# A change to a kernel

A Trainium2 kernel in Tile for eight cores. Each change is traced through the code before it is run; then its result is given, and at the end why.

## The inputs

From the reference program:

~~~python
D_MODEL = 1024
BATCH = 1
SEQ = 1024
DEPTH = 1
D_BRANCH = D_MODEL
N_BRANCH = 3
CONV_K = 31
HGRN_HEAD = 128
HGRN_HEADS = D_BRANCH // HGRN_HEAD
HGRN_CHUNK = 64
FOX_HEAD = 64
FOX_HEADS = D_BRANCH // FOX_HEAD
Q_BLOCK = 128
EPS = 1e-6
SPLIT_SIZES = (D_BRANCH, D_BRANCH, D_BRANCH,
               D_BRANCH, D_BRANCH, D_BRANCH, D_BRANCH,
               D_BRANCH, D_BRANCH, D_BRANCH, D_BRANCH, FOX_HEADS,
               N_BRANCH * D_MODEL)
N_IN = sum(SPLIT_SIZES)
kernel_name = 'hybrid_conv_hgrn2_fox_gated'
_drawn_inputs = setup_float32
def setup_float32(seed: int = 0) -> dict:
    key = jax.random.key(0)
    ks = jax.random.split(key, 15)
    nrm = jax.random.normal
    return {
        'x': nrm(ks[0], (BATCH, SEQ, D_MODEL), jnp.float32),
        'norm_g': 1.0 + 0.02 * nrm(ks[1], (DEPTH, D_MODEL), jnp.float32),
        'w_in': nrm(ks[2], (DEPTH, D_MODEL, N_IN), jnp.float32) * D_MODEL ** -0.5,
        'conv_w': nrm(ks[3], (DEPTH, CONV_K, D_BRANCH), jnp.float32) * CONV_K ** -0.5,
        'conv_b': 0.02 * nrm(ks[4], (DEPTH, D_BRANCH), jnp.float32),
        'conv_ln_g': 1.0 + 0.02 * nrm(ks[5], (DEPTH, D_BRANCH), jnp.float32),
        'conv_ln_b': 0.02 * nrm(ks[6], (DEPTH, D_BRANCH), jnp.float32),
        'hgrn_lb_logits': 0.5 * nrm(ks[7], (DEPTH, D_BRANCH), jnp.float32),
        'hgrn_norm_g': 1.0 + 0.02 * nrm(ks[8], (DEPTH, D_BRANCH), jnp.float32),
        'fox_f_bias': 2.0 + 0.1 * nrm(ks[9], (DEPTH, FOX_HEADS), jnp.float32),
        'fox_qn_g': 1.0 + 0.02 * nrm(ks[10], (DEPTH, FOX_HEAD), jnp.float32),
        'fox_kn_g': 1.0 + 0.02 * nrm(ks[11], (DEPTH, FOX_HEAD), jnp.float32),
        'w_branch': nrm(ks[12], (DEPTH, N_BRANCH, D_BRANCH, D_MODEL), jnp.float32) * D_BRANCH ** -0.5,
        'w_out': nrm(ks[13], (DEPTH, D_MODEL, D_MODEL), jnp.float32) * (0.5 * D_MODEL ** -0.5),
    }
def setup_float32(seed=0):
    import zlib
    import numpy as np
    out = dict(_drawn_inputs(seed))
    spreads = {}
    factors = {'norm_g': 8.0,
     'conv_b': 32.439,
     'conv_ln_g': 48.739,
     'conv_ln_b': 48.325,
     'hgrn_norm_g': 37.629,
     'fox_f_bias': 8.0,
     'fox_qn_g': 8.0,
     'fox_kn_g': 8.0}
    for name, (base, spread) in spreads.items():
        noise = np.random.default_rng([zlib.crc32(name.encode()), seed]).standard_normal(out[name].shape)
        drawn = base * np.exp(spread * noise) if base else spread * noise
        out[name] = __import__('jax').numpy.asarray(drawn.astype(out[name].dtype))
    for name, factor in factors.items():
        out[name] = (out[name] * factor).astype(out[name].dtype)
    return out
def setup_inputs():
    return {k: jnp.asarray(v).astype(jnp.bfloat16) for k, v in setup_float32(0).items()}
~~~

## The kernel

This version passes the check below.

~~~python
import concourse.bass as bass
from concourse import mybir
dt = mybir.dt
AF = mybir.ActivationFunctionType
ALU = mybir.AluOpType
AX = mybir.AxisListType
ET = mybir.EngineType
GROUP = [list(range(8))]
B16 = dt.bfloat16
F32 = dt.float32
ALL = ("core_a", "core_b", "hbm")
OFF = dict(a_val=0, a_glu=1024, a_gate=2048, b_q=3072, b_f=4096, b_i=5120, b_gate=6144,
           c_q=7168, c_k=8192, c_v=9216, c_gate=10240, c_f=11264, merge=11280)
def input_shard_spec():
    return {
        "x": (None, ALL, None),
        "conv_w": (None, None, ALL),
        "conv_b": (None, ALL),
        "conv_ln_g": (None, ALL),
        "conv_ln_b": (None, ALL),
        "hgrn_norm_g": (None, ALL),
        "fox_f_bias": (None, ALL),
    }
def kernel(tc, ins, outs):
    nc = tc.nc
    with tc.sbuf_pool(name="cst", bufs=1) as cst, \
            tc.sbuf_pool(name="wk", bufs=2) as wkp, tc.psum_pool(name="ps", bufs=1) as ps:
        pid = nc.sync.partition_id()
        with tc.manual_schedule(engines={ET.SP}):
            body(tc, nc, ins, outs, pid, cst, wkp, ps)
def body(tc, nc, ins, outs, pid, cst, wkp, ps):
    V, S, G, PE, SY = nc.vector, nc.scalar, nc.gpsimd, nc.tensor, nc.sync
    w_d = ins["w_in"][0]
    wk = w_d.rearrange("(k p) n -> p k n", p=128)
    out = outs[0]
    def mm():
        return ps.tile([128, 512], F32, name="mm", tag="mm", bufs=6)
    def tt():
        return ps.tile([128, 8, 128], B16, name="tt", tag="tt", bufs=2)
    TAGS = dict(yp="w_b_f", yct="w_b_q", ysq="w_c_q", zz="w_b_gate", ya="w_a_glu", A="w_a_val", yb="w_a_gate", yc="w_c_gate",
                KT="w_c_k", Sb="thg", yaT="uph", ybT="k1", ycT="q0", mixT="FP", mix="f", gth="W", junk="sga", h="sgb", E2="wtok")
    for n in ("wm0", "wm1", "wm2", "wb0", "wb1", "wb2", "wo", "full"):
        TAGS[n] = "big"
    def sb(shape, d, name):
        tag = TAGS.get(name, name)
        return cst.tile(shape, d, name=name, tag=tag, bufs=4 if tag == "big" else 1)
    def w4(name, shape=(128, 512)):
        return wkp.tile(list(shape), F32, name=name, tag="w4", bufs=4)
    def w2(name, shape=(128, 512)):
        return wkp.tile(list(shape), B16, name=name, tag="w2", bufs=5)
    xown = sb([128, 1024], B16, "xown")
    SY.dma_start(out=xown[:], in_=ins["x"][0])
    ones = sb([128, 128], B16, "ones")
    G.memset(ones[:], 1.0)
    idm = sb([128, 128], B16, "idm")
    G.affine_select(out=idm[:], in_=ones[:], pattern=[[-1, 128]], compare_op=ALU.is_equal, fill=0.0, base=0, channel_multiplier=1)
    vecs = sb([16, 128], B16, "vecs")
    V.memset(vecs[:], 0.0)
    S.dma_start(out=vecs[0:8], in_=ins["norm_g"].rearrange("a (k d) -> (a k) d", k=8))
    for r, n in enumerate(("conv_ln_g", "conv_ln_b", "hgrn_norm_g")):
        S.dma_start(out=vecs[8 + r:9 + r], in_=ins[n][:, :])
    for c in range(2):
        S.dma_start(out=vecs[11:12, 64 * c:64 * c + 64], in_=ins["fox_qn_g"][:, :])
        S.dma_start(out=vecs[12:13, 64 * c:64 * c + 64], in_=ins["fox_kn_g"][:, :])
    wts = {}
    def load_w(n):
        t = sb([128, 8, 128], B16, "w_" + n)
        SY.dma_start(out=t[:], in_=wk[:, :, bass.ds(pid * 128 + OFF[n], 128)])
        wts[n] = t
    for n in ("a_glu", "a_val", "b_f"):
        load_w(n)
    mhalf = sb([128, 8], F32, "mhalf")
    V.memset(mhalf[:], -0.5)
    epst = sb([128, 2], F32, "epst")
    V.memset(epst[:, 0:1], 1e-6)
    V.memset(epst[:, 1:2], 4e-6)
    ss = sb([128, 4], F32, "ss")
    junk = sb([128, 1024], B16, "junk")
    S.activation(junk[:], xown[:], AF.Square, scale=1.0 / 32, accum_out=ss[:, 0:1])
    V.tensor_scalar(out=ss[:, 1:2], in0=ss[:, 0:1], scalar1=1e-6, scalar2=None, op0=ALU.add)
    G.tensor_tensor(out=ss[:, 2:3], in0=ss[:, 1:2], in1=mhalf[:, 0:1], op=ALU.pow)
    h = sb([128, 1024], B16, "h")
    V.tensor_scalar(out=h[:], in0=xown[:], scalar1=ss[:, 2:3], scalar2=None, op0=ALU.mult)
    vT_ps = tt()
    PE.transpose(vT_ps[:, 0, 0:16], vecs[:], idm[0:16, 0:16])
    vT = sb([128, 16], F32, "vT")
    V.tensor_copy(vT[:], vT_ps[:, 0, 0:16])
    gT = vT[:, 0:8]
    hown = [sb([128, 4, 128], B16, "hown%d" % j) for j in range(2)]
    hT = [sb([128, 8, 4, 128], B16, "hT%d" % j) for j in range(2)]
    for j in range(2):
        p = tt()
        for k in range(4):
            PE.transpose(p[:, k], h[:, 512 * j + 128 * k:512 * j + 128 * k + 128], idm[:])
        V.tensor_tensor(out=hown[j][:], in0=p[:, 0:4], in1=gT[:, 4 * j:4 * j + 4].unsqueeze(2).to_broadcast([128, 4, 128]), op=ALU.mult)
    with tc.collective(replica_groups=GROUP, shared_outs=[hT[0][:], hT[1][:]], sems=2) as cc:
        incs = [cc.remote_dma_broadcast_einops(hT[j][:], hown[j][:], remote_sem=cc.sems[j], repeat="R p k t -> S p R k t") for j in range(2)]
        for j in range(2):
            cc.wait_inc(cc.sems[j], incs[j], acquire=[hT[j][:]])
    load_w("b_q")
    wtok = sb([128, 8, 258], B16, "wtok")
    SY.dma_start(out=wtok[:, :, 0:128], in_=wk[:, :, bass.ds(pid * 128 + OFF["b_i"], 128)])
    SY.dma_start(out=wtok[:, :, 128:256], in_=wk[:, :, bass.ds(pid * 128 + OFF["c_v"], 128)])
    SY.dma_start(out=wtok[:, :, 256:258], in_=wk[:, :, bass.ds(pid * 2 + OFF["c_f"], 2)])
    fb = sb([128, 2], B16, "fb")
    S.dma_start(out=fb[:], in_=ins["fox_f_bias"][:, :].to_broadcast([128, 2]))
    for n in ("c_q", "c_k"):
        load_w(n)
    cwd = sb([128, 4, 4, 32], B16, "cwd")
    V.memset(cwd[:], 0.0)
    cb4 = sb([128, 4], B16, "cb4")
    for q in range(4):
        S.dma_start(out=cwd[32 * q:32 * q + 31, :, q, :], in_=ins["conv_w"][0].rearrange("t (g c) -> t g c", g=4))
        S.dma_start(out=cb4[32 * q:32 * q + 32, :], in_=ins["conv_b"].rearrange("o (g c) -> (o c) g", g=4))
    for n in ("a_gate", "b_gate", "c_gate"):
        load_w(n)
    onef = sb([128, 128], F32, "onef")
    V.memset(onef[:], 1.0)
    trif = sb([128, 128], F32, "trif")
    G.affine_select(out=trif[:], in_=onef[:], pattern=[[1, 128]], compare_op=ALU.is_ge, fill=0.0, base=0, channel_multiplier=-1)
    negm = sb([128, 128], B16, "negm")
    zer = sb([128, 128], B16, "zer")
    V.memset(zer[:], 0.0)
    G.affine_select(out=negm[:], in_=zer[:], pattern=[[-1, 128]], compare_op=ALU.is_ge, fill=-1e30, base=0, channel_multiplier=1)
    b2 = sb([128, 2], B16, "b2")
    V.memset(b2[:], 0.0)
    V.memset(b2[0:64, 0:1], 1.0)
    V.memset(b2[64:128, 1:2], 1.0)
    i64 = sb([128, 64], dt.int16, "i64")
    G.memset(i64[:], 1)
    HS = [2, 4, 8, 16, 32, 64]
    masks = {}
    mE = sb([128, 64], dt.int16, "mE")
    G.affine_select(out=mE[:], in_=i64[:], pattern=[[-2, 64]], compare_op=ALU.is_equal, fill=0.0, base=0, channel_multiplier=1)
    mO = sb([128, 64], dt.int16, "mO")
    G.affine_select(out=mO[:], in_=i64[:], pattern=[[-2, 64]], compare_op=ALU.is_ge, fill=0.0, base=0, channel_multiplier=1)
    G.affine_select(out=mO[:], in_=mO[:], pattern=[[2, 64]], compare_op=ALU.is_ge, fill=0.0, base=1, channel_multiplier=-1)
    for H in HS:
        nb = 64 // H
        m = sb([128, 64], dt.int16, "msk%d" % H)
        mv = m[:].rearrange("p (n h) -> p n h", h=H)
        G.affine_select(out=mv, in_=i64[:].rearrange("p (n h) -> p n h", h=H), pattern=[[-2 * H, nb], [0, H]], compare_op=ALU.is_ge, fill=0.0, base=0, channel_multiplier=1)
        G.affine_select(out=mv, in_=mv, pattern=[[2 * H, nb], [0, H]], compare_op=ALU.is_ge, fill=0.0, base=H - 1, channel_multiplier=-1)
        masks[H] = m
    E = sb([128, 16, 128], B16, "E")
    G.tensor_tensor(out=E[:], in0=idm[:, 0:16].unsqueeze(2).to_broadcast([128, 16, 128]), in1=idm[:, 32:48].unsqueeze(2).to_broadcast([128, 16, 128]), op=ALU.add)
    hg = sb([128, 4], F32, "hg")
    V.tensor_scalar(out=hg[:, 0:2], in0=vT[:, 8:10], scalar1=0.5, scalar2=None, op0=ALU.mult)
    V.tensor_scalar(out=hg[:, 2:3], in0=vT[:, 10:11], scalar1=0.5, scalar2=None, op0=ALU.mult)
    gqk = sb([128, 1], F32, "gqk")
    V.tensor_tensor(out=gqk[:], in0=vT[:, 11:12], in1=vT[:, 12:13], op=ALU.mult)
    V.tensor_scalar(out=gqk[:], in0=gqk[:], scalar1=0.125, scalar2=None, op0=ALU.mult)
    def hrhs(k, hf):
        return hT[k // 4][:, 4 * hf:4 * hf + 4, k % 4, :]
    def proj(n, hf, ev):
        p = mm()
        for k in range(8):
            PE.matmul(p[:], lhsT=wts[n][:, k], rhs=hrhs(k, hf), start=k == 0, stop=k == 7)
        ev(p, slice(512 * hf, 512 * hf + 512), hf)
    uph = sb([128, 4, 256], B16, "uph")
    thg = sb([128, 1024], B16, "thg")
    U = sb([128, 4, 264], B16, "U")
    V.memset(U[:, :, 0:8], 0.0)
    def ev_glu(p, sl, hf):
        S.activation(thg[:, sl], p[:], AF.Tanh, scale=0.5)
    def ev_val(p, sl, hf):
        V.scalar_tensor_tensor(out=uph[:, :, 128 * hf:128 * hf + 128].rearrange("p q u -> p u q"), in0=thg[:, sl].rearrange("p (u q) -> p u q", q=4), scalar=1.0,
                               in1=p[:].rearrange("p (u q) -> p u q", q=4), op0=ALU.add, op1=ALU.mult)
    pgv = [(n, hf, mm()) for n in ("a_glu", "a_val") for hf in range(2)]
    for j in range(2):
        for n, hf, p in pgv:
            for k in range(4 * j, 4 * j + 4):
                PE.matmul(p[:], lhsT=wts[n][:, k], rhs=hrhs(k, hf), start=k == 0, stop=k == 7)
            if j == 1:
                (ev_glu if n == "a_glu" else ev_val)(p, slice(512 * hf, 512 * hf + 512), hf)
    for q in range(4):
        for g in range(4):
            SY.dma_start(out=U[32 * q:32 * q + 32, g, 8:264], in_=uph[32 * g:32 * g + 32, q, :])
    wm, wb = [], []
    def load_big(name, src):
        t = sb([128, 8, 1024], B16, name)
        for k in range(0, 8, 2):
            SY.dma_start(out=t[:, k:k + 2], in_=src[128 * k:128 * k + 256].rearrange("(k p) n -> p k n", p=128))
        return t
    for b in range(3):
        wm.append(load_big("wm%d" % b, w_d[:, OFF["merge"] + 1024 * b:OFF["merge"] + 1024 * b + 1024]))
    wb.append(load_big("wb0", ins["w_branch"][0, 0]))
    f = sb([128, 1024], F32, "f")
    k1 = sb([128, 1024], B16, "k1")
    q0 = sb([128, 1024], B16, "q0")
    Qs = sb([128, 1024], B16, "Qs")
    Ks = sb([128, 1024], B16, "Ks")
    def ev_f(p, sl, hf):
        th = w4("thf")
        S.activation(th[:], p[:], AF.Tanh, scale=0.5)
        V.tensor_scalar(out=f[:, sl], in0=th[:], scalar1=0.5, scalar2=0.5, op0=ALU.mult, op1=ALU.add)
        V.tensor_scalar(out=k1[:, sl], in0=th[:], scalar1=-0.5, scalar2=0.5, op0=ALU.mult, op1=ALU.add)
    def ev_silu2(dst):
        def fn(p, sl, hf):
            th = w2("ths")
            S.activation(th[:], p[:], AF.Tanh, scale=0.5)
            V.scalar_tensor_tensor(out=dst[:, sl], in0=th[:], scalar=1.0, in1=p[:], op0=ALU.add, op1=ALU.mult)
        return fn
    for hf in range(2):
        proj("b_f", hf, ev_f)
    for hf in range(2):
        proj("b_q", hf, ev_silu2(q0))
    sel = sb([128, 36], B16, "sel")
    for q in range(4):
        G.affine_select(out=sel[32 * q:32 * q + 32], in_=ones[32 * q:32 * q + 32, 0:36], pattern=[[1, 36]], compare_op=ALU.is_equal, fill=0.0, base=-30 - q, channel_multiplier=1)
    i32 = sb([128, 32], B16, "i32")
    for q in range(4):
        G.tensor_copy(i32[32 * q:32 * q + 32], idm[32 * q:32 * q + 32, 32 * q:32 * q + 32])
    W = sb([128, 144, 32], B16, "W")
    Tt = sb([128, 144], B16, "Tt")
    def conv_w():
        pT = mm()
        for g in range(4):
            PE.matmul(pT[:, 36 * g:36 * g + 36], lhsT=cwd[:, g].rearrange("p q c -> p (q c)"), rhs=sel[:], start=True, stop=True)
        V.tensor_copy(Tt[:], pT[:, 0:144])
        G.tensor_tensor(out=W[:], in0=Tt[:].unsqueeze(2).to_broadcast([128, 144, 32]), in1=i32[:].unsqueeze(1).to_broadcast([128, 144, 32]), op=ALU.mult)
    vb = sb([128, 8, 128], B16, "vb")
    vc = sb([128, 8, 128], B16, "vc")
    fl = sb([128, 8, 2], F32, "fl")
    def tokv(i):
        p = mm()
        for k in range(8):
            PE.matmul(p[:, 0:258], lhsT=hT[k // 4][:, i, k % 4, :], rhs=wtok[:, k], start=k == 0, stop=k == 7)
        S.activation(vb[:, i], p[:, 0:128], AF.Copy)
        S.activation(vc[:, i], p[:, 128:256], AF.Copy)
        V.tensor_tensor(out=fl[:, i], in0=p[:, 256:258], in1=fb[:], op=ALU.add)
    A = sb([128, 8, 128], B16, "A")
    G.memset(A[:], 0.0)
    q0v = q0[:].rearrange("p (c t two) -> p c t two", c=8, two=2)
    Av = A[:].rearrange("p c (t two) -> p c t two", two=2)
    ksv = Ks[:].rearrange("p (n two) -> p n two", two=2)
    k1v = k1[:].rearrange("p (n two) -> p n two", two=2)
    fv = f[:].rearrange("p (n two) -> p n two", two=2)
    LP = {}
    def lad_even():
        p = mm()
        for c in range(8):
            PE.matmul(p[:, 64 * c:64 * c + 64], lhsT=k1[:, 128 * c:128 * c + 128], rhs=q0v[:, c, :, 0], start=True, stop=True)
        G.tensor_tensor(out=ksv[:, :, 0], in0=k1v[:, :, 0], in1=fv[:, :, 1], op=ALU.mult)
        G.tensor_copy(ksv[:, :, 1], k1v[:, :, 1])
        V.tensor_tensor(out=Qs[:], in0=q0[:], in1=f[:], op=ALU.mult)
        V.copy_predicated(Av[:, :, :, 0], mE[:].unsqueeze(1).to_broadcast([128, 8, 64]), p[:].rearrange("p (c t) -> p c t", c=8))
    def up(H, PL, npl):
        pv2 = PL[:].rearrange("p (n two) -> p n two", two=2)
        n2 = npl // 2
        qv_ = Qs[:].rearrange("p (n two h) -> p n two h", two=2, h=H)
        kv_ = Ks[:].rearrange("p (n two h) -> p n two h", two=2, h=H)
        nPL = sb([128, n2], F32, "PL%d" % (2 * H))
        V.tensor_tensor(out=nPL[:], in0=pv2[:, :, 0], in1=pv2[:, :, 1], op=ALU.mult)
        if H >= 2:
            G.tensor_tensor(out=kv_[:, :, 0, :], in0=kv_[:, :, 0, :], in1=pv2[:, :, 1].unsqueeze(2).to_broadcast([128, n2, H]), op=ALU.mult)
        V.tensor_tensor(out=qv_[:, :, 1, :], in0=qv_[:, :, 1, :], in1=pv2[:, :, 0].unsqueeze(2).to_broadcast([128, n2, H]), op=ALU.mult)
        return nPL, n2
    def lad_odd():
        p = mm()
        for c in range(8):
            PE.matmul(p[:, 64 * c:64 * c + 64], lhsT=Ks[:, 128 * c:128 * c + 128], rhs=q0v[:, c, :, 1], start=True, stop=True)
        LP[2] = up(1, f, 1024)
        V.copy_predicated(Av[:, :, :, 1], mO[:].unsqueeze(1).to_broadcast([128, 8, 64]), p[:].rearrange("p (c t) -> p c t", c=8))
    def lad(H):
        qc = Qs[:].rearrange("p (c n two h) -> p c n two h", c=8, two=2, h=H)
        Ah = A[:].rearrange("p c (n two h) -> p c n two h", two=2, h=H)
        nbk = 64 // H
        p = mm()
        for c in range(8):
            PE.matmul(p[:, 64 * c:64 * c + 64].rearrange("p (n h) -> p n h", h=H), lhsT=Ks[:, 128 * c:128 * c + 128], rhs=qc[:, c, :, 1, :], start=True, stop=True)
        LP[2 * H] = up(H, *LP[H])
        pv = p[:].rearrange("p (c n h) -> p c n h", c=8, h=H)
        mk = masks[H][:].rearrange("p (n h) -> p n h", h=H)
        V.copy_predicated(Ah[:, :, :, 1, :], mk.unsqueeze(1).to_broadcast([128, 8, nbk, H]), pv)
    Qa = [sb([128, 1024], B16, "Qa%d" % hd) for hd in range(2)]
    Ka = [sb([128, 1024], B16, "Ka%d" % hd) for hd in range(2)]
    G.memset(Qa[0][64:128], 1.0)
    G.memset(Qa[1][0:64], 1.0)
    raws = {}
    stq = ps.tile([128, 512], F32, name="mm", tag="mm", bufs=6)
    def ev_qk(a):
        def fn(p, sl, hf):
            raw = wkp.tile([128, 512], F32, name="raw", tag="raw", bufs=4)
            S.activation(raw[:], p[:], AF.Copy)
            sq = w2("sqqk")
            G.tensor_tensor(out=sq[:], in0=raw[:], in1=raw[:], op=ALU.mult)
            raws[a, hf] = raw, sq
        return fn
    def qk_stats(a, hf):
        sq = raws[a, hf][1]
        for i4 in range(4):
            PE.matmul(stq[:, 0:32].rearrange("p (a h i) -> p a h i", a=2, h=2)[:, a, :, 4 * hf + i4], lhsT=sq[:, 128 * i4:128 * i4 + 128], rhs=b2[:], start=True, stop=True)
    la = sb([128, 16], F32, "la")
    lsn = sb([128, 8, 2], F32, "lsn")
    rqk = sb([128, 32], F32, "rqk")
    ST2 = sb([128, 128], B16, "ST2")
    V.memset(ST2[:], 0.0)
    STT2 = sb([128, 128], B16, "STT2")
    def small_logs():
        flf = fl[:].rearrange("p a b -> p (a b)")
        V.scalar_tensor_tensor(out=la[:], in0=flf, scalar=-1.0, in1=flf, op0=ALU.mult, op1=ALU.min)
        S.activation(la[:], la[:], AF.Exp)
        S.activation(la[:], la[:], AF.Ln, bias=1.0)
        S.activation(rqk[:], stq[:, 0:32], AF.Ln, scale=1.0 / 64, bias=epst[:, 0:1])
        S.activation(rqk[:], rqk[:], AF.Exp, scale=-0.5)
        V.tensor_copy(ST2[:, 0:32], rqk[:])
        V.tensor_tensor(out=ST2[:, 32:64], in0=rqk[:], in1=ST2[:, 0:32], op=ALU.subtract)
        V.tensor_scalar(out=lsn[:].rearrange("p a b -> p (a b)"), in0=flf, scalar1=0.0, scalar2=None, op0=ALU.min)
        V.tensor_tensor(out=lsn[:].rearrange("p a b -> p (a b)"), in0=la[:], in1=lsn[:].rearrange("p a b -> p (a b)"), op=ALU.subtract)
    E2l = []
    def mk_E2():
        E2 = sb([128, 2, 8, 128], B16, "E2")
        ida = idm[:, 0:32].rearrange("p (a h i) -> p a h i", a=2, h=2)
        idb = idm[:, 32:64].rearrange("p (a h i) -> p a h i", a=2, h=2)
        for a in range(2):
            for hd in range(2):
                G.tensor_tensor(out=E2[:, a, :, 64 * hd:64 * hd + 64], in0=ida[:, a, hd].unsqueeze(2).to_broadcast([128, 8, 64]),
                                in1=idb[:, a, hd].unsqueeze(2).to_broadcast([128, 8, 64]), op=ALU.add)
        E2l.append(E2)
    def qk_apply_t():
        pS = tt()
        PE.transpose(pS[:, 0], ST2[:], idm[:])
        V.tensor_copy(STT2[:], pS[:, 0])
    def qk_apply(a, hf):
        p = mm()
        for i4 in range(4):
            PE.matmul(p[:, 128 * i4:128 * i4 + 128], lhsT=E2l[0][:, a, 4 * hf + i4], rhs=STT2[:], start=True, stop=True)
        raw = raws[a, hf][0]
        sl = slice(512 * hf, 512 * hf + 512)
        for hd in range(2):
            ps_ = slice(64 * hd, 64 * hd + 64)
            if a == 0:
                V.scalar_tensor_tensor(out=Qa[hd][ps_, sl], in0=raw[ps_], scalar=gqk[ps_], in1=p[ps_], op0=ALU.mult, op1=ALU.mult)
            else:
                V.tensor_tensor(out=Ka[hd][ps_, sl], in0=raw[ps_], in1=p[ps_], op=ALU.mult)
    lex = sb([128, 8, 2], F32, "lex")
    nF = sb([128, 8, 2], F32, "nF")
    FP = sb([128, 8, 128], B16, "FP")
    G.memset(FP[:], 0.0)
    def fcum1():
        V.memset(lex[:, 0], 0.0)
        for i in range(1, 8):
            V.tensor_tensor(out=lex[:, i], in0=lex[:, i - 1], in1=lsn[:, i - 1], op=ALU.add)
        pF = mm()
        PE.matmul(pF[:, 0:16], lhsT=trif[:], rhs=lsn[:].rearrange("p a b -> p (a b)"), start=True, stop=False)
        PE.matmul(pF[:, 0:16], lhsT=onef[:], rhs=lex[:].rearrange("p a b -> p (a b)"), start=False, stop=True)
        V.tensor_copy(nF[:].rearrange("p a b -> p (a b)"), pF[:, 0:16])
        for part in range(3):
            for hd in range(2):
                col = part + (64 if hd == 0 else 0)
                V.tensor_copy(FP[:, :, col], nF[:, :, hd])
                if part < 2:
                    V.tensor_tensor(out=nF[:, :, hd], in0=nF[:, :, hd], in1=FP[:, :, col], op=ALU.subtract)
    def fcum2():
        for hf in range(2):
            p = mm()
            for i in range(4):
                PE.matmul(p[:, 128 * i:128 * i + 128], lhsT=FP[:, 4 * hf + i], rhs=idm[:], start=True, stop=True)
            sl = slice(512 * hf, 512 * hf + 512)
            S.activation(Ka[0][64:128, sl], p[64:128], AF.Copy)
            S.activation(Ka[1][0:64, sl], p[0:64], AF.Copy)
    sg = {n: sb([128, 1024], B16, "sg" + n) for n in "abc"}
    yp = sb([128, 4, 256], B16, "yp")
    yct = sb([128, 4, 256], B16, "yct")
    def conv(gg):
        p = mm()
        for g2 in range(2):
            g = 2 * gg + g2
            for m in range(9):
                PE.matmul(p[:, 256 * g2:256 * g2 + 256], lhsT=W[:, 36 * g + 4 * m:36 * g + 4 * m + 4, :].rearrange("p a c -> p (a c)"),
                          rhs=U[:, g, 8 - m:264 - m], start=m == 0, stop=m == 8)
        for g2 in range(2):
            g = 2 * gg + g2
            S.activation(yp[:, g], p[:, 256 * g2:256 * g2 + 256], AF.Identity, scale=0.5, bias=cb4[:, g:g + 1])
            for q in range(4):
                SY.dma_start(out=yct[32 * g:32 * g + 32, q, :], in_=yp[32 * q:32 * q + 32, g, :])
    yf = yct[:].rearrange("p q u -> p (q u)")
    ysq = sb([128, 1024], B16, "ysq")
    st = sb([128, 16], F32, "st")
    sta = sb([128, 8, 16], F32, "sta")
    STT = sb([128, 128], B16, "STT")
    ST = sb([128, 128], B16, "ST")
    V.memset(ST[:], 0.0)
    def conv_stats():
        S.activation(ysq[:], yf, AF.Square)
        pst = mm()
        for i in range(8):
            PE.matmul(pst[:, i:i + 1], lhsT=yf[:, 128 * i:128 * i + 128], rhs=ones[:, 0:1], start=True, stop=True)
            PE.matmul(pst[:, 8 + i:9 + i], lhsT=ysq[:, 128 * i:128 * i + 128], rhs=ones[:, 0:1], start=True, stop=True)
        V.tensor_copy(st[:], pst[:, 0:16])
        with tc.collective(replica_groups=GROUP, shared_outs=[sta[:]], sems=1) as cc:
            inc = cc.remote_dma_broadcast_einops(sta[:], st[:], remote_sem=cc.sems[0], repeat="R p f -> S p R f")
            cc.wait_inc(cc.sems[0], inc, acquire=[sta[:]])
    def conv_stats2():
        tot = sb([128, 16], F32, "tot")
        V.tensor_reduce(out=tot[:], in_=sta[:].rearrange("p r f -> p f r"), axis=AX.X, op=ALU.add)
        V.tensor_scalar(out=tot[:], in0=tot[:], scalar1=1.0 / 1024, scalar2=None, op0=ALU.mult)
        var = sb([128, 8], F32, "var")
        V.tensor_tensor(out=var[:], in0=tot[:, 0:8], in1=tot[:, 0:8], op=ALU.mult)
        V.tensor_tensor(out=var[:], in0=tot[:, 8:16], in1=var[:], op=ALU.subtract)
        V.tensor_scalar(out=var[:], in0=var[:], scalar1=0.0, scalar2=1e-6, op0=ALU.max, op1=ALU.add)
        rn = sb([128, 16], F32, "rn")
        G.tensor_tensor(out=rn[:, 0:8], in0=var[:], in1=mhalf[:], op=ALU.pow)
        V.scalar_tensor_tensor(out=rn[:, 8:16], in0=tot[:, 0:8], scalar=-1.0, in1=rn[:, 0:8], op0=ALU.mult, op1=ALU.mult)
        V.tensor_copy(ST[:, 0:16], rn[:])
        V.tensor_tensor(out=ST[:, 32:48], in0=rn[:], in1=ST[:, 0:16], op=ALU.subtract)
    def conv_t():
        pS = tt()
        PE.transpose(pS[:, 0], ST[:], idm[:])
        V.tensor_copy(STT[:], pS[:, 0])
    ya = sb([128, 1024], B16, "ya")
    zz = sb([128, 4, 256], B16, "zz")
    def conv_apply(hf):
        pr, pn = mm(), mm()
        for i in range(4):
            PE.matmul(pr[:, 128 * i:128 * i + 128], lhsT=E[:, 4 * hf + i], rhs=STT[:], start=True, stop=True)
            PE.matmul(pn[:, 128 * i:128 * i + 128], lhsT=E[:, 8 + 4 * hf + i], rhs=STT[:], start=True, stop=True)
        sl = slice(512 * hf, 512 * hf + 512)
        z1 = w4("z1")
        V.tensor_tensor(out=z1[:], in0=yf[:, sl], in1=pr[:], op=ALU.mult)
        z2 = w4("z2")
        V.tensor_tensor(out=z2[:], in0=z1[:], in1=pn[:], op=ALU.add)
        th = w2("thz")
        S.activation(th[:], z2[:], AF.Tanh, scale=hg[:, 0:1], bias=hg[:, 1:2])
        z3 = w2("z3")
        V.tensor_scalar(out=z3[:], in0=z2[:], scalar1=vT[:, 8:9], scalar2=vT[:, 9:10], op0=ALU.mult, op1=ALU.add)
        V.scalar_tensor_tensor(out=zz[:].rearrange("p q u -> p (q u)")[:, sl], in0=th[:], scalar=1.0, in1=z3[:], op0=ALU.add, op1=ALU.mult)
        if hf == 1:
            V.scalar_tensor_tensor(out=ya[:].rearrange("p (u q) -> p u q", q=4), in0=zz[:].rearrange("p q u -> p u q"), scalar=0.25,
                                   in1=sg["a"][:].rearrange("p (u q) -> p u q", q=4), op0=ALU.mult, op1=ALU.mult)
    def a2a(src, name):
        dst = sb([128, 8, 128], B16, name)
        with tc.collective(replica_groups=GROUP, shared_outs=[dst[:]], sems=1) as cc:
            inc = cc.remote_dma_broadcast_einops(dst[:], src[:].rearrange("p (s t) -> p s t", s=8), remote_sem=cc.sems[0], rearrange="R p S f -> S p R f")
            cc.wait_inc(cc.sems[0], inc, acquire=[dst[:]])
        return dst
    KT = sb([128, 8, 128], B16, "KT")
    Sb = sb([128, 8, 128], B16, "Sb")
    Sf = [sb([128, 128], F32, "Sf%d" % i) for i in range(2)]
    yb = sb([128, 1024], B16, "yb")
    def st_t():
        pK = tt()
        for c in range(8):
            PE.transpose(pK[:, c], Ks[:, 128 * c:128 * c + 128], idm[:])
        S.activation(KT[:], pK[:], AF.Copy)
    def st_kv(hf):
        PL = LP[128][0]
        p = mm()
        cs = [c for c in range(4 * hf, 4 * hf + 4) if c < 7]
        for c in cs:
            PE.matmul(p[:, 128 * (c % 4):128 * (c % 4) + 128], lhsT=KT[:, c], rhs=vb[:, c], start=True, stop=True)
        for c in cs:
            dst = Sf[c % 2]
            if c == 0:
                V.tensor_copy(dst[:], p[:, 0:128])
            else:
                V.scalar_tensor_tensor(out=dst[:], in0=Sf[(c + 1) % 2][:], scalar=PL[:, c:c + 1], in1=p[:, 128 * (c % 4):128 * (c % 4) + 128], op0=ALU.mult, op1=ALU.add)
            S.activation(Sb[:, c + 1], dst[:], AF.Copy)
    oss = sb([128, 24], F32, "oss")
    on = sb([128, 8, 128], B16, "on")
    def st_out(hf):
        po = mm()
        for c4 in range(4):
            c = 4 * hf + c4
            o = po[:, 128 * c4:128 * c4 + 128]
            PE.matmul(o, lhsT=A[:, c], rhs=vb[:, c], start=True, stop=c == 0)
            if c > 0:
                PE.matmul(o, lhsT=Qs[:, 128 * c:128 * c + 128], rhs=Sb[:, c], start=False, stop=True)
        jk = w2("osq")
        for c4 in range(4):
            S.activation(jk[:, 128 * c4:128 * c4 + 128], po[:, 128 * c4:128 * c4 + 128], AF.Square, accum_out=oss[:, 4 * hf + c4:4 * hf + c4 + 1])
        o4 = slice(4 * hf, 4 * hf + 4)
        V.tensor_scalar(out=oss[:, 8 + 4 * hf:12 + 4 * hf], in0=oss[:, o4], scalar1=1.0 / 128, scalar2=4e-6, op0=ALU.mult, op1=ALU.add)
        G.tensor_tensor(out=oss[:, 16 + 4 * hf:20 + 4 * hf], in0=oss[:, 8 + 4 * hf:12 + 4 * hf], in1=mhalf[:, 0:4], op=ALU.pow)
        V.tensor_tensor(out=on[:, o4], in0=po[:].rearrange("p (c v) -> p c v", c=4), in1=oss[:, 16 + 4 * hf:20 + 4 * hf].unsqueeze(2).to_broadcast([128, 4, 128]), op=ALU.mult)
    def st_fin():
        pT2 = tt()
        for c in range(8):
            PE.transpose(pT2[:, c], on[:, c], idm[:])
        V.scalar_tensor_tensor(out=yb[:].rearrange("p (c t) -> p c t", c=8), in0=pT2[:], scalar=hg[:, 2:3], in1=sg["b"][:].rearrange("p (c t) -> p c t", c=8), op0=ALU.mult, op1=ALU.mult)
    yc = sb([128, 1024], B16, "yc")
    nm = sb([128, 8, 2, 2], F32, "nm")
    den = sb([128, 8, 2, 2], F32, "den")
    Ps, PTs, pvs = {}, {}, {}
    def att_a(i, hd):
        L = 128 * (i + 1)
        pieces = [(0, min(L, 512))] + ([(512, L)] if L > 512 else [])
        sp = []
        qs = Qa[hd][:, 128 * i:128 * i + 128]
        for pi, (c0, c1) in enumerate(pieces):
            s = mm()
            last = c1 == L
            e = c1 - 128 if last else c1
            if e > c0:
                PE.matmul(s[:, 0:e - c0], lhsT=qs, rhs=Ka[hd][:, c0:e], start=True, stop=True)
            if last:
                PE.matmul(s[:, e - c0:c1 - c0], lhsT=qs, rhs=Ka[hd][:, e:c1], start=True, stop=False)
                PE.matmul(s[:, e - c0:c1 - c0], lhsT=idm[:], rhs=negm[:], start=False, stop=True)
            V.tensor_reduce(out=nm[:, i, hd, pi:pi + 1], in_=s[:, 0:c1 - c0], axis=AX.X, op=ALU.max, negate=True)
            sp.append(s)
        if len(pieces) == 2:
            V.tensor_tensor(out=nm[:, i, hd, 0:1], in0=nm[:, i, hd, 0:1], in1=nm[:, i, hd, 1:2], op=ALU.min)
        P = wkp.tile([128, 1024], B16, name="P", bufs=3)
        for pi, (c0, c1) in enumerate(pieces):
            S.activation(P[:, c0:c1], sp[pi][:, 0:c1 - c0], AF.Exp, bias=nm[:, i, hd, 0:1], accum_out=den[:, i, hd, pi:pi + 1])
        if len(pieces) == 2:
            V.tensor_tensor(out=den[:, i, hd, 0:1], in0=den[:, i, hd, 0:1], in1=den[:, i, hd, 1:2], op=ALU.add)
        V.reciprocal(den[:, i, hd, 0:1], den[:, i, hd, 0:1])
        Ps[i, hd] = P
    def att_b(i, hd):
        pt = tt()
        for j in range(i + 1):
            PE.transpose(pt[:, j], Ps[i, hd][:, 128 * j:128 * j + 128], idm[:])
        PT = wkp.tile([128, 8, 128], B16, name="PT", bufs=3)
        V.tensor_copy(PT[:, 0:i + 1], pt[:, 0:i + 1])
        PTs[i, hd] = PT
    yqs = {}
    def att_c(i, hd):
        pv = mm()
        for j in range(i + 1):
            PE.matmul(pv[:, 0:64], lhsT=PTs[i, hd][:, j], rhs=vc[:, j, 64 * hd:64 * hd + 64], start=j == 0, stop=j == i)
        if hd == 0:
            yqs[i] = wkp.tile([128, 128], B16, name="yq", bufs=3)
        V.tensor_scalar(out=yqs[i][:, 64 * hd:64 * hd + 64], in0=pv[:, 0:64], scalar1=den[:, i, hd, 0:1], scalar2=0.5, op0=ALU.mult, op1=ALU.mult)
    def att_d(i):
        pq = tt()
        PE.transpose(pq[:, 0], yqs[i][:], idm[:])
        V.tensor_tensor(out=yc[:, 128 * i:128 * i + 128], in0=pq[:, 0], in1=sg["c"][:, 128 * i:128 * i + 128], op=ALU.mult)
    gth = sb([128, 3, 8, 128], B16, "gth")
    mix = sb([128, 8, 128], F32, "mix")
    mixT = sb([128, 8, 128], B16, "mixT")
    yT = {}
    def merge(b, hf):
        p = mm()
        for i in range(4):
            ii = 4 * hf + i
            for k in range(8):
                PE.matmul(p[:, 128 * i:128 * i + 128], lhsT=wm[b][:, k, 128 * ii:128 * ii + 128], rhs=hown[k // 4][:, k % 4], start=k == 0, stop=k == 7)
        S.activation(gth[:, b, 4 * hf:4 * hf + 4].rearrange("p i t -> p (i t)"), p[:], AF.Tanh, scale=0.5)
    def branch(b, hf, first=False, last=False):
        p = mm()
        for i in range(4):
            ii = 4 * hf + i
            for c in range(8):
                PE.matmul(p[:, 128 * i:128 * i + 128], lhsT=wb[b][:, c, 128 * ii:128 * ii + 128], rhs=yT[b][:, c], start=c == 0, stop=c == 7)
        sl = slice(4 * hf, 4 * hf + 4)
        pv = p[:].rearrange("p (i t) -> p i t", i=4)
        if first:
            V.scalar_tensor_tensor(out=mix[:, sl], in0=gth[:, b, sl], scalar=1.0, in1=pv, op0=ALU.add, op1=ALU.mult)
        else:
            t = w4("tmix", (128, 4, 128))
            V.scalar_tensor_tensor(out=t[:], in0=gth[:, b, sl], scalar=1.0, in1=pv, op0=ALU.add, op1=ALU.mult)
            V.tensor_tensor(out=mixT[:, sl] if last else mix[:, sl], in0=mix[:, sl], in1=t[:], op=ALU.add)
    tokv(0)
    conv_w()
    lad_even()
    tokv(1)
    tokv(2)
    lad_odd()
    tokv(3)
    tokv(4)
    lad(2)
    tokv(5)
    tokv(6)
    lad(4)
    tokv(7)
    mk_E2()
    proj("c_q", 0, ev_qk(0))
    lad(8)
    proj("c_q", 1, ev_qk(0))
    qk_stats(0, 0)
    lad(16)
    proj("c_k", 0, ev_qk(1))
    qk_stats(0, 1)
    lad(32)
    proj("c_k", 1, ev_qk(1))
    qk_stats(1, 0)
    lad(64)
    conv(0)
    qk_stats(1, 1)
    small_logs()
    conv(1)
    st_t()
    fcum1()
    qk_apply_t()
    proj("a_gate", 0, ev_silu2(sg["a"]))
    st_kv(0)
    qk_apply(0, 0)
    qk_apply(0, 1)
    st_kv(1)
    proj("a_gate", 1, ev_silu2(sg["a"]))
    qk_apply(1, 0)
    qk_apply(1, 1)
    fcum2()
    conv_stats()
    proj("b_gate", 0, ev_silu2(sg["b"]))
    st_out(0)
    proj("b_gate", 1, ev_silu2(sg["b"]))
    conv_stats2()
    st_out(1)
    conv_t()
    units = [(i, hd) for i in range(7, -1, -1) for hd in range(2)]
    fillers = [
        lambda: proj("c_gate", 0, ev_silu2(sg["c"])),
        lambda: (conv_apply(0), proj("c_gate", 1, ev_silu2(sg["c"]))),
        lambda: (conv_apply(1), st_fin()),
        lambda: (yT.__setitem__(0, a2a(ya, "yaT")), merge(0, 0)),
        lambda: (yT.__setitem__(1, a2a(yb, "ybT")), merge(0, 1)),
        lambda: merge(1, 0), lambda: (wb.append(load_big("wb1", ins["w_branch"][0, 1])), merge(1, 1)),
        lambda: merge(2, 0), lambda: (merge(2, 1), wb.append(load_big("wb2", ins["w_branch"][0, 2]))),
        lambda: branch(0, 0, first=True), lambda: branch(0, 1, first=True),
        lambda: branch(1, 0),
    ]
    nu = len(units)
    for n in range(nu + 2):
        if n < nu:
            att_a(*units[n])
        if n >= 2:
            i, hd = units[n - 2]
            att_c(i, hd)
            if hd == 1:
                att_d(i)
        if fillers and n < nu:
            fillers.pop(0)()
        if 1 <= n <= nu:
            att_b(*units[n - 1])
    for fl_ in fillers:
        fl_()
    yT[2] = a2a(yc, "ycT")
    wo = load_big("wo", ins["w_out"][0])
    branch(1, 1)
    for hf in range(2):
        branch(2, hf, last=True)
    osb2 = [sb([128, 512], B16, "osb2%d" % hf) for hf in range(2)]
    full = sb([128, 2, 8, 512], B16, "full")
    for hf in range(2):
        p = mm()
        sl = slice(512 * hf, 512 * hf + 512)
        for i in range(8):
            PE.matmul(p[:], lhsT=mixT[:, i], rhs=wo[:, i, sl], start=i == 0, stop=i == 7)
        V.scalar_tensor_tensor(out=osb2[hf][:], in0=p[:], scalar=0.5, in1=xown[:, sl], op0=ALU.mult, op1=ALU.add)
    with tc.collective(replica_groups=GROUP, shared_outs=[full[:]], sems=2) as cc:
        incs = [cc.remote_dma_broadcast_einops(full[:, hf], osb2[hf][:], remote_sem=cc.sems[hf], repeat="R p f -> S p R f") for hf in range(2)]
        for hf in range(2):
            cc.wait_inc(cc.sems[hf], incs[hf], acquire=[full[:, hf]])
    for hf in range(2):
        SY.dma_start(out=out[0].rearrange("(r p) f -> p r f", p=128)[:, :, 512 * hf:512 * hf + 512], in_=full[:, hf])
~~~

## The check

Each version is built for the chip and then run in the instruction-level simulator with its race detector on. The run must end, and the outputs must be finite and agree with the reference within bounds. A version can fail by a data race, a semaphore race, a deadlock, NaN or inf, wrong values, a read of memory that it has not written, or a refusal by the build. The simulator fills memory that was never written with NaN and refuses most reads of bytes that still belong to an earlier tile. Tile gives a tile its slot at its first write; tiles of one tag take their slots in the order in which the code first writes them, while other ready work may be reordered; a deadlock over slots is found when the kernel is built.

## Change 1, to the kernel above

~~~diff
--- before.py
+++ after.py
@@ -38,8 +38,8 @@
     def tt():
         return ps.tile([128, 8, 128], B16, name="tt", tag="tt", bufs=2)
     TAGS = dict(yp="w_b_f", yct="w_b_q", ysq="w_c_q", zz="w_b_gate", ya="w_a_glu", A="w_a_val", yb="w_a_gate", yc="w_c_gate",
-                KT="w_c_k", Sb="thg", yaT="uph", ybT="k1", ycT="q0", mixT="FP", mix="f", gth="W", junk="sga", h="sgb", E2="wtok")
-    for n in ("wm0", "wm1", "wm2", "wb0", "wb1", "wb2", "wo", "full"):
+                KT="w_c_k", Sb="thg", yaT="uph", ybT="k1", ycT="q0", mixT="FP", mix="f", gth="W", wo0="hT0", wo1="hT1", junk="sga", h="sgb", E2="wtok")
+    for n in ("wm0", "wm1", "wm2", "wb0", "wb1", "wb2", "full"):
         TAGS[n] = "big"
     def sb(shape, d, name):
         tag = TAGS.get(name, name)
@@ -56,19 +56,22 @@
     G.affine_select(out=idm[:], in_=ones[:], pattern=[[-1, 128]], compare_op=ALU.is_equal, fill=0.0, base=0, channel_multiplier=1)
     vecs = sb([16, 128], B16, "vecs")
     V.memset(vecs[:], 0.0)
-    S.dma_start(out=vecs[0:8], in_=ins["norm_g"].rearrange("a (k d) -> (a k) d", k=8))
+    G.dma_start(out=vecs[0:8], in_=ins["norm_g"].rearrange("a (k d) -> (a k) d", k=8))
     for r, n in enumerate(("conv_ln_g", "conv_ln_b", "hgrn_norm_g")):
-        S.dma_start(out=vecs[8 + r:9 + r], in_=ins[n][:, :])
+        G.dma_start(out=vecs[8 + r:9 + r], in_=ins[n][:, :])
     for c in range(2):
-        S.dma_start(out=vecs[11:12, 64 * c:64 * c + 64], in_=ins["fox_qn_g"][:, :])
-        S.dma_start(out=vecs[12:13, 64 * c:64 * c + 64], in_=ins["fox_kn_g"][:, :])
+        G.dma_start(out=vecs[11:12, 64 * c:64 * c + 64], in_=ins["fox_qn_g"][:, :])
+        G.dma_start(out=vecs[12:13, 64 * c:64 * c + 64], in_=ins["fox_kn_g"][:, :])
     wts = {}
     def load_w(n):
         t = sb([128, 8, 128], B16, "w_" + n)
         SY.dma_start(out=t[:], in_=wk[:, :, bass.ds(pid * 128 + OFF[n], 128)])
         wts[n] = t
-    for n in ("a_glu", "a_val", "b_f"):
+    for n in ("a_glu", "a_val"):
         load_w(n)
+    wtok = sb([128, 8, 258], B16, "wtok")
+    SY.dma_start(out=wtok[:, :, 0:128], in_=wk[:, :, bass.ds(pid * 128 + OFF["b_i"], 128)])
+    SY.dma_start(out=wtok[:, :, 128:256], in_=wk[:, :, bass.ds(pid * 128 + OFF["c_v"], 128)])
     mhalf = sb([128, 8], F32, "mhalf")
     V.memset(mhalf[:], -0.5)
     epst = sb([128, 2], F32, "epst")
@@ -76,8 +79,9 @@
     V.memset(epst[:, 1:2], 4e-6)
     ss = sb([128, 4], F32, "ss")
     junk = sb([128, 1024], B16, "junk")
-    S.activation(junk[:], xown[:], AF.Square, scale=1.0 / 32, accum_out=ss[:, 0:1])
-    V.tensor_scalar(out=ss[:, 1:2], in0=ss[:, 0:1], scalar1=1e-6, scalar2=None, op0=ALU.add)
+    S.activation(junk[:, 0:640], xown[:, 0:640], AF.Square, scale=1.0 / 32, accum_out=ss[:, 0:1])
+    V.scalar_tensor_tensor(out=junk[:, 640:1024], in0=xown[:, 640:1024], scalar=1.0 / 1024, in1=xown[:, 640:1024], op0=ALU.mult, op1=ALU.mult, accum_out=ss[:, 3:4])
+    V.scalar_tensor_tensor(out=ss[:, 1:2], in0=ss[:, 0:1], scalar=1e-6, in1=ss[:, 3:4], op0=ALU.add, op1=ALU.add)
     G.tensor_tensor(out=ss[:, 2:3], in0=ss[:, 1:2], in1=mhalf[:, 0:1], op=ALU.pow)
     h = sb([128, 1024], B16, "h")
     V.tensor_scalar(out=h[:], in0=xown[:], scalar1=ss[:, 2:3], scalar2=None, op0=ALU.mult)
@@ -97,21 +101,18 @@
         incs = [cc.remote_dma_broadcast_einops(hT[j][:], hown[j][:], remote_sem=cc.sems[j], repeat="R p k t -> S p R k t") for j in range(2)]
         for j in range(2):
             cc.wait_inc(cc.sems[j], incs[j], acquire=[hT[j][:]])
-    load_w("b_q")
-    wtok = sb([128, 8, 258], B16, "wtok")
-    SY.dma_start(out=wtok[:, :, 0:128], in_=wk[:, :, bass.ds(pid * 128 + OFF["b_i"], 128)])
-    SY.dma_start(out=wtok[:, :, 128:256], in_=wk[:, :, bass.ds(pid * 128 + OFF["c_v"], 128)])
+    V.tensor_copy(wtok[:, 0, 256:257], hT[1][:, 7, 3, 0:1])
     SY.dma_start(out=wtok[:, :, 256:258], in_=wk[:, :, bass.ds(pid * 2 + OFF["c_f"], 2)])
+    for n in ("c_q", "c_k", "b_f", "b_q"):
+        load_w(n)
     fb = sb([128, 2], B16, "fb")
-    S.dma_start(out=fb[:], in_=ins["fox_f_bias"][:, :].to_broadcast([128, 2]))
-    for n in ("c_q", "c_k"):
-        load_w(n)
+    G.dma_start(out=fb[:], in_=ins["fox_f_bias"][:, :].to_broadcast([128, 2]))
     cwd = sb([128, 4, 4, 32], B16, "cwd")
     V.memset(cwd[:], 0.0)
     cb4 = sb([128, 4], B16, "cb4")
     for q in range(4):
-        S.dma_start(out=cwd[32 * q:32 * q + 31, :, q, :], in_=ins["conv_w"][0].rearrange("t (g c) -> t g c", g=4))
-        S.dma_start(out=cb4[32 * q:32 * q + 32, :], in_=ins["conv_b"].rearrange("o (g c) -> (o c) g", g=4))
+        G.dma_start(out=cwd[32 * q:32 * q + 31, :, q, :], in_=ins["conv_w"][0].rearrange("t (g c) -> t g c", g=4))
+        G.dma_start(out=cb4[32 * q:32 * q + 32, :], in_=ins["conv_b"].rearrange("o (g c) -> (o c) g", g=4))
     for n in ("a_gate", "b_gate", "c_gate"):
         load_w(n)
     onef = sb([128, 128], F32, "onef")
@@ -201,10 +202,6 @@
             S.activation(th[:], p[:], AF.Tanh, scale=0.5)
             V.scalar_tensor_tensor(out=dst[:, sl], in0=th[:], scalar=1.0, in1=p[:], op0=ALU.add, op1=ALU.mult)
         return fn
-    for hf in range(2):
-        proj("b_f", hf, ev_f)
-    for hf in range(2):
-        proj("b_q", hf, ev_silu2(q0))
     sel = sb([128, 36], B16, "sel")
     for q in range(4):
         G.affine_select(out=sel[32 * q:32 * q + 32], in_=ones[32 * q:32 * q + 32, 0:36], pattern=[[1, 36]], compare_op=ALU.is_equal, fill=0.0, base=-30 - q, channel_multiplier=1)
@@ -483,6 +480,7 @@
     nm = sb([128, 8, 2, 2], F32, "nm")
     den = sb([128, 8, 2, 2], F32, "den")
     Ps, PTs, pvs = {}, {}, {}
+    last_dve, last_pe = [None], [None]
     def att_a(i, hd):
         L = 128 * (i + 1)
         pieces = [(0, min(L, 512))] + ([(512, L)] if L > 512 else [])
@@ -506,14 +504,17 @@
             S.activation(P[:, c0:c1], sp[pi][:, 0:c1 - c0], AF.Exp, bias=nm[:, i, hd, 0:1], accum_out=den[:, i, hd, pi:pi + 1])
         if len(pieces) == 2:
             V.tensor_tensor(out=den[:, i, hd, 0:1], in0=den[:, i, hd, 0:1], in1=den[:, i, hd, 1:2], op=ALU.add)
-        V.reciprocal(den[:, i, hd, 0:1], den[:, i, hd, 0:1])
+        last_dve[0] = V.reciprocal(den[:, i, hd, 0:1], den[:, i, hd, 0:1])
         Ps[i, hd] = P
     def att_b(i, hd):
         pt = tt()
         for j in range(i + 1):
             PE.transpose(pt[:, j], Ps[i, hd][:, 128 * j:128 * j + 128], idm[:])
         PT = wkp.tile([128, 8, 128], B16, name="PT", bufs=3)
-        V.tensor_copy(PT[:, 0:i + 1], pt[:, 0:i + 1])
+        if hd == 0:
+            V.tensor_copy(PT[:, 0:i + 1], pt[:, 0:i + 1])
+        else:
+            S.activation(PT[:, 0:i + 1], pt[:, 0:i + 1], AF.Copy)
         PTs[i, hd] = PT
     yqs = {}
     def att_c(i, hd):
@@ -536,14 +537,14 @@
         for i in range(4):
             ii = 4 * hf + i
             for k in range(8):
-                PE.matmul(p[:, 128 * i:128 * i + 128], lhsT=wm[b][:, k, 128 * ii:128 * ii + 128], rhs=hown[k // 4][:, k % 4], start=k == 0, stop=k == 7)
+                last_pe[0] = PE.matmul(p[:, 128 * i:128 * i + 128], lhsT=wm[b][:, k, 128 * ii:128 * ii + 128], rhs=hown[k // 4][:, k % 4], start=k == 0, stop=k == 7)
         S.activation(gth[:, b, 4 * hf:4 * hf + 4].rearrange("p i t -> p (i t)"), p[:], AF.Tanh, scale=0.5)
     def branch(b, hf, first=False, last=False):
         p = mm()
         for i in range(4):
             ii = 4 * hf + i
             for c in range(8):
-                PE.matmul(p[:, 128 * i:128 * i + 128], lhsT=wb[b][:, c, 128 * ii:128 * ii + 128], rhs=yT[b][:, c], start=c == 0, stop=c == 7)
+                last_pe[0] = PE.matmul(p[:, 128 * i:128 * i + 128], lhsT=wb[b][:, c, 128 * ii:128 * ii + 128], rhs=yT[b][:, c], start=c == 0, stop=c == 7)
         sl = slice(4 * hf, 4 * hf + 4)
         pv = p[:].rearrange("p (i t) -> p i t", i=4)
         if first:
@@ -552,66 +553,56 @@
             t = w4("tmix", (128, 4, 128))
             V.scalar_tensor_tensor(out=t[:], in0=gth[:, b, sl], scalar=1.0, in1=pv, op0=ALU.add, op1=ALU.mult)
             V.tensor_tensor(out=mixT[:, sl] if last else mix[:, sl], in0=mix[:, sl], in1=t[:], op=ALU.add)
-    tokv(0)
-    conv_w()
-    lad_even()
-    tokv(1)
-    tokv(2)
-    lad_odd()
-    tokv(3)
-    tokv(4)
-    lad(2)
-    tokv(5)
-    tokv(6)
-    lad(4)
-    tokv(7)
     mk_E2()
-    proj("c_q", 0, ev_qk(0))
-    lad(8)
-    proj("c_q", 1, ev_qk(0))
-    qk_stats(0, 0)
-    lad(16)
-    proj("c_k", 0, ev_qk(1))
-    qk_stats(0, 1)
-    lad(32)
-    proj("c_k", 1, ev_qk(1))
-    qk_stats(1, 0)
-    lad(64)
-    conv(0)
-    qk_stats(1, 1)
+    for i in range(8):
+        tokv(i)
+        if i == 3:
+            conv_w()
+    for a in range(2):
+        for hf in range(2):
+            proj(("c_q", "c_k")[a], hf, ev_qk(a))
+            qk_stats(a, hf)
     small_logs()
-    conv(1)
-    st_t()
     fcum1()
     qk_apply_t()
-    proj("a_gate", 0, ev_silu2(sg["a"]))
-    st_kv(0)
-    qk_apply(0, 0)
-    qk_apply(0, 1)
-    st_kv(1)
-    proj("a_gate", 1, ev_silu2(sg["a"]))
-    qk_apply(1, 0)
-    qk_apply(1, 1)
     fcum2()
-    conv_stats()
-    proj("b_gate", 0, ev_silu2(sg["b"]))
-    st_out(0)
-    proj("b_gate", 1, ev_silu2(sg["b"]))
-    conv_stats2()
-    st_out(1)
-    conv_t()
+    for a in range(2):
+        for hf in range(2):
+            qk_apply(a, hf)
+    for hf in range(2):
+        proj("b_f", hf, ev_f)
+    for hf in range(2):
+        proj("b_q", hf, ev_silu2(q0))
+    conv(0)
+    conv(1)
+    def late(fn, ref):
+        def run():
+            with tc.issue_after(ref[0].ins):
+                fn()
+        return run
+    lads = [lad_even, lad_odd] + [lambda H=H: lad(H) for H in HS]
+    steps = {n: [] for n in range(18)}
+    for n, fn in enumerate(lads):
+        steps[n + 1].append(fn)
+    for j, n in enumerate("aabbcc"):
+        steps[j].append(lambda n=n, j=j: proj(n + "_gate", j % 2, ev_silu2(sg[n])))
+    steps[1].append(conv_stats)
+    steps[4].append(late(conv_stats2, last_dve))
+    steps[5] += [conv_t, lambda: conv_apply(0)]
+    steps[6] += [lambda: conv_apply(1), lambda: yT.__setitem__(0, a2a(ya, "yaT"))]
+    for j in range(6):
+        steps[6 + j].append(lambda j=j: merge(j // 2, j % 2))
+    steps[9].append(st_t)
+    steps[10].append(lambda: st_kv(0))
+    steps[11].append(lambda: st_kv(1))
+    steps[12].append(lambda: st_out(0))
+    steps[13].append(lambda: st_out(1))
+    steps[14] += [st_fin, lambda: yT.__setitem__(1, a2a(yb, "ybT"))]
+    steps[8].append(lambda: wb.append(load_big("wb1", ins["w_branch"][0, 1])))
+    steps[10].append(lambda: wb.append(load_big("wb2", ins["w_branch"][0, 2])))
+    steps[12].append(late(lambda: branch(0, 0, first=True), last_pe))
+    steps[13].append(lambda: branch(0, 1, first=True))
     units = [(i, hd) for i in range(7, -1, -1) for hd in range(2)]
-    fillers = [
-        lambda: proj("c_gate", 0, ev_silu2(sg["c"])),
-        lambda: (conv_apply(0), proj("c_gate", 1, ev_silu2(sg["c"]))),
-        lambda: (conv_apply(1), st_fin()),
-        lambda: (yT.__setitem__(0, a2a(ya, "yaT")), merge(0, 0)),
-        lambda: (yT.__setitem__(1, a2a(yb, "ybT")), merge(0, 1)),
-        lambda: merge(1, 0), lambda: (wb.append(load_big("wb1", ins["w_branch"][0, 1])), merge(1, 1)),
-        lambda: merge(2, 0), lambda: (merge(2, 1), wb.append(load_big("wb2", ins["w_branch"][0, 2]))),
-        lambda: branch(0, 0, first=True), lambda: branch(0, 1, first=True),
-        lambda: branch(1, 0),
-    ]
     nu = len(units)
     for n in range(nu + 2):
         if n < nu:
@@ -621,24 +612,27 @@
             att_c(i, hd)
             if hd == 1:
                 att_d(i)
-        if fillers and n < nu:
-            fillers.pop(0)()
         if 1 <= n <= nu:
             att_b(*units[n - 1])
-    for fl_ in fillers:
-        fl_()
+        for fn in steps[n]:
+            fn()
     yT[2] = a2a(yc, "ycT")
-    wo = load_big("wo", ins["w_out"][0])
+    wo = []
+    for j in range(2):
+        t = sb([128, 4, 1024], B16, "wo%d" % j)
+        SY.dma_start(out=t[:], in_=ins["w_out"][0, 512 * j:512 * j + 512].rearrange("(k p) n -> p k n", p=128))
+        wo.append(t)
+    late(lambda: branch(1, 0), last_pe)()
     branch(1, 1)
-    for hf in range(2):
-        branch(2, hf, last=True)
+    late(lambda: branch(2, 0, last=True), last_pe)()
+    branch(2, 1, last=True)
     osb2 = [sb([128, 512], B16, "osb2%d" % hf) for hf in range(2)]
     full = sb([128, 2, 8, 512], B16, "full")
     for hf in range(2):
         p = mm()
         sl = slice(512 * hf, 512 * hf + 512)
         for i in range(8):
-            PE.matmul(p[:], lhsT=mixT[:, i], rhs=wo[:, i, sl], start=i == 0, stop=i == 7)
+            PE.matmul(p[:], lhsT=mixT[:, i], rhs=wo[i // 4][:, i % 4, sl], start=i == 0, stop=i == 7)
         V.scalar_tensor_tensor(out=osb2[hf][:], in0=p[:], scalar=0.5, in1=xown[:, sl], op0=ALU.mult, op1=ALU.add)
     with tc.collective(replica_groups=GROUP, shared_outs=[full[:]], sems=2) as cc:
         incs = [cc.remote_dma_broadcast_einops(full[:, hf], osb2[hf][:], remote_sem=cc.sems[hf], repeat="R p f -> S p R f") for hf in range(2)]
~~~

### Trace

1. The hunks, in order.
 - Tags: `wo0="hT0"`, `wo1="hT1"` added, `wo` leaves "big".
 - `vecs` loads move from `S` to `G` DMAs.
 - `wtok` is allocated and partly loaded earlier; `b_f` loads later.
 - The sum of squares is split between `S` (640 columns) and `V` (384).
 - After the gather, a `V.tensor_copy` writes one `wtok` element, the c_f DMA follows, then c_q, c_k, b_f, b_q load; `fb`, `cwd`, `cb4` load on `G`.
 - The b_f and b_q projections move later.
 - `last_dve`, `last_pe` are recorded; `att_b` evacuates on `S` for hd 1.
 - The main sequence is rebuilt with `mk_E2()` first, then a `steps` table run at the end of each attention trip.
 - `wo` becomes two tiles and `branch` calls gain `issue_after`.

2. Do the new tags fit? `hT0` is 8\*4\*128\*2 = 8192 B per partition and `wo0` is 4\*1024\*2 = 8192 B. `hT` readers are `proj` and `tokv`, all written before the `wo` DMAs, and `cc.wait_inc(..., acquire=[hT[j][:]])` has received every remote piece. SBUF does not grow, as both tags existed.

3. The "big" tag has 4 slots: wm0, wm1, wm2, wb0 fill them. wb1 loads in steps[8], after merge(0,0) and merge(0,1) in steps 6 and 7. wb2 loads in steps[10], after merge(1,\*) in 8 and 9. `full` can follow merge(2,\*) in 10 and 11. SP keeps code order, and each release precedes its load there.

4. Split norm: `ss[:,0]` holds the sum of (x/32)^2 over 640 columns, and `ss[:,3]` holds x\*x/1024 over 384. The third line forms ss0 + 1e-6 + ss3, the same quantity as before. All operands are SBUF starting at partition 0, so the two Vector inputs share a quadrant. The column ranges of `junk` are disjoint.

5. `wtok`: the one-element copy is bf16 to bf16 and is overwritten by the c_f DMA of columns 256:258. `tokv` reads columns 0:258, all loaded. The copy reads `hT[1]`, so the small DMA comes after the gather. Its bytes are complete before tokv(0).

6. `mk_E2()` before `tokv`: does E2, with tag "wtok" and one slot, wait in a cycle? E2's first write waits for the last `tokv` read. `tokv` needs `hT`, `wtok`, `fb`, a PSUM slot, `S` and `V`; none needs E2 or a GpSimd instruction placed after `mk_E2`. conv_w's `W` product is needed only by `conv`. So E2 is merely delayed until tokv(7) has read, and `qk_apply` reads it later.

7. Moved blocks against their tags: `yp` reuses w_b_f and `yct` w_b_q. The b_f and b_q projections still precede conv(0). `lad_even` in steps[1] needs k1, q0 and f, written before the loop. `lad(64)` runs in steps[8] and sets `LP[128]`; `st_kv(0)` reads it in steps[10]. `gth` (tag W) first appears in steps[6], after `conv`. `mix` (tag f) first appears in steps[12], after `up(1, f, 1024)` in steps[2].

8. `late`: `ref[0].ins` is evaluated when `run` is called. In steps[4], `last_dve` holds trip 4's reciprocal; in steps[12], `last_pe` holds a merge matmul. Both precede the instructions queued behind them, so these edges point backwards only.

9. The gates: `for j, n in enumerate("aabbcc")` puts a_gate in steps 0 and 1, b_gate in 2 and 3, c_gate half 0 in steps[4] and half 1 in steps[5]. Who reads each?
 - `sg["a"]`: `conv_apply(1)`, steps[6]. Written by then.
 - `sg["b"]`: `st_fin`, steps[14]. Written by then.
 - `sg["c"]`: `att_d(i)`, inside the loop and before that trip's steps.

10. The loop by hand for `sg["c"]`. `units` is (7,0), (7,1), (6,0), (6,1), ...
 - n=0: att_a(7,0); steps[0], a_gate half 0.
 - n=1: att_a(7,1), att_b(7,0); steps[1].
 - n=2: att_c(7,0); hd is 0, so no att_d; steps[2], b_gate half 0.
 - n=3: units[1] = (7,1), hd == 1, so `att_d(7)` runs `V.tensor_tensor(out=yc[:, 896:1024], in0=pq[:, 0], in1=sg["c"][:, 896:1024], ...)`. steps[3] only then adds b_gate half 1.
 - n=5: att_d(6) reads columns 768:896, again before steps[5].
 - n=7: att_d(5) comes after both halves are written.

 The only writer of `sg["c"]` is `ev_silu2(sg[n])`. Columns 512:1024 come from half 1, in steps[5]. The old list ran both c_gate projections at n=0 and n=1, ahead of n=3; that ordering is gone.

11. Could reordering save the read? Dependencies follow the traced order, in which the read precedes the write. The later write would be held behind the read, not the reverse. `sg["c"]` has its own tag "sgc", so no earlier tile supplies bytes; `junk` and `h` use sga and sgb. In the traced order the tile has no first write at all ahead of the read at n=3.

12. Does a slot wait stop things sooner? `yc` reuses w_c_gate, so att_d(7) waits for the half 1 matmuls. They need `hT`, the weights and an mm slot. att_d(7) and att_d(6) can hold both `tt` slots meanwhile. att_b of units[4] then stalls, but the P and PT tiles for trip 5 need only att_b up to units[3]. The projection precedes conv_t's `tt` tile, so the printed lines show no cycle here.

13. The remaining places: att_b's `S.activation` copy reads PSUM and writes SBUF bf16, which ScalarE may do. `wo[i // 4][:, i % 4, sl]` maps i=0..7 onto rows 512j + 128k, matching the old layout.

14. Ranking: the read of `sg["c"]` before any write of the columns it reads, at n=3 and again at n=5, holds on every schedule. The expected failure is an unwritten read. A build refusal or a deadlock around `yc` is the lesser alternative.

Verdict before the run: it reads memory that it has not written, or goes out of bounds (chance of passing: 4 in 100).

### Result

The version read memory that it had not written, or went out of bounds.

~~~text
concourse.bass_interp.WorkerFailure: Worker process crashed during simulation: 1 (exit code 1), 2 (exit code 1), 7 (exit code 1)
Worker 1 raised RuntimeError: Attempt to read data for sbuf tensor sgc_367 (id: 84) accessed memory that's uninitialized
(The other workers' errors are in this exception's `raised`, and on stderr.)
~~~

## Trying a fix

Step 10 found this fault: worker 1's unwritten sbuf tensor sgc_367 is sg["c"], read by att_d(7) at n=3 although "aabbcc" writes half 1 only in steps[5]. Half 1 must be complete by steps[2]; "ccaabb" completes it in steps[1] and leaves the table intact.

~~~diff
--- before.py
+++ after.py
@@ -585,5 +585,5 @@
     for n, fn in enumerate(lads):
         steps[n + 1].append(fn)
-    for j, n in enumerate("aabbcc"):
+    for j, n in enumerate("ccaabb"):
         steps[j].append(lambda n=n, j=j: proj(n + "_gate", j % 2, ev_silu2(sg[n])))
     steps[1].append(conv_stats)
~~~

Both halves of sg["c"] precede every att_d, and yc's slot is released before att_d(7). The a gate ends in steps[3], before conv_apply(1); the b gate ends in steps[5], listed before conv_apply(0) writes zz over w_b_gate, and before st_fin. No tile or byte is added. Left over are faults past the old stop, such as the split sum's accum_out or a race around the reused hT slots; these weigh moderately. Chance of passing: 84 in 100.

The patched version passed the check.

The run confirms that moving the c_gate projections to `steps[0]` and `steps[1]` lets the whole program pass; the patched version was not run on a chip. It cures the fault, since `sg["c"]` now has its producer ahead of all its readers. It adds no wait and gives up no other part of the change; only the order of the gates differs, with the a and b halves two trips later. The risks the forecast named did not show.

## Why change 1 failed

The rule comes from the code and the message: Tile's dependencies follow code order, so a tile's producer must be written ahead of its consumer. Before the change, the first two entries of `fillers` ran both c_gate halves at n=0 and n=1, ahead of the first `att_d`.

By the code, a chip would multiply two blocks of `yc` by leftover SBUF bytes, so it would be harmed too (not run).

The trace in hindsight. Step 10 decided it: its trips n=3 and n=5 and its column ranges recount correctly, and step 9 had already named `att_d` as the reader ahead of that trip's steps.

One false step, without effect. Step 2 says "`hT` readers are `proj` and `tokv`". The `pgv` loop's matmuls read both tiles as well, and `V.tensor_copy(wtok[:, 0, 256:257], hT[1][:, 7, 3, 0:1])` reads `hT[1]`. All of these stand before the `wo` DMAs, so the conclusion holds. The same step words it loosely when it says that `cc.wait_inc` "has received every remote piece": the call itself declares the count, and later instructions, the reads of `hT[j]` among them, wait for it.

The result settles step 14's alternatives: the program was built and simulated, so neither a build refusal nor a slot deadlock around `yc` came first. Step 12's finding of no cycle agrees with that. The trace named no second fault, and the pass of the patched version showed none behind the first.

To carry over. When straight-line calls or a filler list become a per-trip schedule table, list for each tile the trip and the place within it of its first write and first read. Check separately for the consumer that runs in the loop body ahead of the table's entries, using the column range it reads.
